# A change to a kernel

A Trainium2 kernel in Tile. Each change is traced through the code before it is run; then its result is given, and at the end why.

## The inputs

From the reference program:

~~~python
D_MODEL = 1024
BATCH = 1
SEQ = 256
DEPTH = 1
HEAD_DIM = 64
D_MIX = D_MODEL
MOBA_HEADS = (D_MIX // 2) // HEAD_DIM
NSA_HEADS = (D_MIX // 2) // HEAD_DIM
NSA_KV_GROUPS = 2
MOBA_BLOCK = 256
MOBA_TOPK = 3
MOBA_QCHUNK = 32
NSA_CMP_LEN = 32
NSA_CMP_STRIDE = 16
NSA_CMP_HIDDEN = 256
NSA_SLC_BLOCK = 64
NSA_SLC_TOPN = 16
NSA_WINDOW = 512
NSA_QCHUNK = 64
NSA_N_GATES = 3
REL_BUCKETS = 32
REL_MAX_EXACT = REL_BUCKETS // 2
REL_MAX_DIST = 128
N_BIAS_HEADS = MOBA_HEADS + NSA_HEADS
D_FF = 2816
RMS_EPS = 1e-6
PROJ_SIZES = (MOBA_HEADS * HEAD_DIM,) * 3 + (NSA_HEADS * HEAD_DIM,) + (NSA_KV_GROUPS * HEAD_DIM,) * 6 + (NSA_HEADS * NSA_N_GATES,)
D_IN_PROJ = sum(PROJ_SIZES)
PROJ_SPLITS = tuple(int(s) for s in np.cumsum(PROJ_SIZES)[:-1])
MIX_WIDTH = D_MODEL
PLE_DIM = 256
DA_WIDTH = MIX_WIDTH // 2
DA_HEADS = 4
DA_V_DIM = DA_WIDTH // DA_HEADS
DA_HEAD_DIM = DA_V_DIM // 2
ROT_DIM = DA_HEAD_DIM // 4
ROPE_THETA = 500000.0
Q_BLOCK = 128
HG_HEADS = 4
CHUNK = 64
def setup_inputs(seed=0):
    out = dict(first_inputs(seed))
    for name, value in second_inputs(seed + 1).items():
        if name != "x":
            out[name + "_2"] = value
    return out
def setup_inputs(seed=0):
    import zlib
    import numpy as np
    out = dict(_drawn_inputs(seed))
    spreads = {}
    factors = {'cmp_pos_k': 3.38,
     'lam_q1_2': 6.765,
     'lam_k1_2': 5.739,
     'lam_q2_2': 174.272,
     'hg_lb_gamma_2': 3.766,
     'hg_norm_g_2': 2.847,
     'ffn_conv_b_2': 6.377,
     'norm_ple_g_2': 21.254,
     'lam_k2_2': 64.0,
     'da_subln_g_2': 3.359,
     'norm_ffn_g_2': 2.862}
    for name, (base, spread) in spreads.items():
        noise = np.random.default_rng([zlib.crc32(name.encode()), seed]).standard_normal(out[name].shape)
        drawn = base * np.exp(spread * noise) if base else spread * noise
        out[name] = jnp.asarray(drawn.astype(out[name].dtype))
    for name, factor in factors.items():
        out[name] = (out[name] * factor).astype(out[name].dtype)
    return out
~~~

## The kernel

This version passes the check below. Parts that the changes do not touch are left out, as marked.

~~~python
import math
import numpy as np
import concourse.bacc as bacc
import concourse.bass as bass
import concourse.tile as tile
from concourse import mybir
from concourse.bass_utils import run_bass_kernel_spmd
F32 = mybir.dt.float32
F32R = mybir.dt.float32r
I32 = mybir.dt.int32
U8 = mybir.dt.uint8
AF = mybir.ActivationFunctionType
ALU = mybir.AluOpType
AX = mybir.AxisListType
PSUM = bass.MemoryType.PSUM
DRAM = bass.MemoryType.DRAM
P = 128
S = 256
D = 1024
KD = D // P
DFF = 2816
KF = DFF // P
NEG = -1e30
EPS = 1e-6
LATE = 3
NL, W_HD, W_HL, W_HX = 1, 2, 2, 1
SHARE = [5, 5, 5]
NG, NS, NT, NO = 4, 2, 1, 1
RM = 33
LEVELS = (1, 2, 4, 8, 16, 32, 64)
GAINS = ["norm_ffn1", "norm_mix", "norm_ffn2", "norm_final", "norm_mix_g_2", "norm_ffn_g_2", "norm_ple_g_2",
         "final_norm_g_2"]
C_GAIN = 0
C_CW = C_GAIN + 8 * len(GAINS)
C_CB = C_CW + 3 * KF
C_GAMMA = C_CB + KF
C_POS = C_GAMMA + 16
C_END = C_POS + 32
R_LAM = 0
R_SUB = 256
R_HGN = 384
R_FREQ = 512
R_END = 520
def _pieces(w):
    k, n = w.shape
    return np.ascontiguousarray(w.reshape(k // P, P, n // 256, 256).transpose(1, 2, 0, 3)).reshape(P, -1)
def _kt(w):
    k, n = w.shape
    return np.ascontiguousarray(w.reshape(k // P, P, n).transpose(1, 0, 2)).reshape(P, -1)
def _col(v):
    return np.asarray(v).reshape(-1, P).T
def _bucket(d):
    n = np.maximum(d, 0)
    nf = np.maximum(n, 1).astype(np.float32)
    large = 16 + (np.log(nf / np.float32(16)) / np.float32(math.log(8.0)) * np.float32(16)).astype(np.int32)
    return np.where(n < 16, n, np.minimum(large, 31))
def _onehot(d):
    r = np.where(d >= 0, _bucket(d), 32)
    return (np.arange(33)[:, None] == r[None, :]).astype(np.float32)
def _constants():
    ident = np.eye(P, dtype=np.float32)
    i = np.arange(512)
    oh = _onehot(255 - i)
    b, m = np.meshgrid(np.arange(16), np.arange(RM), indexing="ij")
    oh3 = _onehot((255 - (16 * m + b - 1)).reshape(-1))
# ... lines 66 to 75 left out
def _layout(inp):
    g = {k: np.asarray(v) for k, v in inp.items()}
    one = lambda n: g[n][0]
    a = {}
    a["xT"] = _kt(np.ascontiguousarray(g["x"][0].T))
    a["pT"] = _kt(np.ascontiguousarray(g["p_2"][0, 0].T))
    for n in ("w_ffn1_gate", "w_ffn1_up", "w_ffn1_down", "w_ffn2_gate", "w_ffn2_up", "w_ffn2_down",
              "w_ffn_gate_2", "w_ffn_up_2", "w_ffn_down_2", "w_in_2", "w_out_2", "w_ple_2", "w_ple_gate_2",
              "cmp_w1_k", "cmp_w1_v"):
        a[n] = _pieces(one(n))
# ... lines 86 to 96 left out
    cols = [_col(g[n].reshape(-1)) for n in GAINS]
    cols.append(one("ffn_conv_w_2").reshape(3, KF, P).transpose(2, 1, 0).reshape(P, -1))
    cols.append(_col(one("ffn_conv_b_2")))
    cols.append(g["hg_lb_gamma_2"].reshape(2, 2, 4, P).transpose(3, 0, 1, 2).reshape(P, 16))
    for n in ("cmp_pos_k", "cmp_pos_v"):
        cols.append(one(n).reshape(16, P).T)
    a["cols"] = np.concatenate(cols, 1)
    freq = np.float32(500000.0) ** (-np.arange(8, dtype=np.float32) / np.float32(8))
# ... lines 105 to 109 left out
class Net:
    def __init__(self, tc, I, out, tap=None):
        self.tc, self.nc, self.I, self.out = tc, tc.nc, I, out
        self.tap = tap or (lambda name, ap: None)
        self.npiece = 0
        self.lanes = []
        self.share = SHARE[0]
    def weave(self, gen):
        lane = [1, gen]
        self.lanes.append(lane)
        return lane
    def tick(self):
        for lane in list(self.lanes):
            lane[0] -= 1
            if lane[0] <= 0:
                self.advance(lane)
    def advance(self, lane):
        lane[0] = next(lane[1], None)
        if lane[0] is None:
            self.lanes.remove(lane)
    def finish(self, lane):
        while lane in self.lanes:
            self.advance(lane)
    def t2(self, name, dt=F32, cols=512):
        return self.p_t2.tile([P, cols], dt, tag="t2", name=name)
    def small(self, cols, name):
        return self.p_sm.tile([P, cols], F32, tag="small", name=name)
    def pg(self, name):
        return self.p_ps.tile([P, 512], F32, tag="g", name=name, bufs=NG)
    def pa(self, name, tag="s"):
        bufs = {"s": NS, "t": NT, "o": NO}[tag]
        return self.p_ps.tile([P, 512], F32, tag=tag, name=name, bufs=bufs)
    def piece(self, name, off, n=2048, parts=1):
        nc = self.nc
        raw = self.p_raw.tile([P, n], F32, tag="raw", name="raw")
        hi = self.p_hi.tile([P, n], F32R, tag="hi", name="hi")
        lo = self.p_lo.tile([P, n], F32R, tag="lo", name="lo")
        self.npiece += 1
        def load(a, b):
            nc.sync.dma_start(out=raw[:, a:b], in_=self.I[name][:, off + a:off + b])
        def split(a, b):
            nc.scalar.copy(hi[:, a:b], raw[:, a:b])
            cut = a + (b - a) * int(self.share) // 8 // 256 * 256
            if cut > a:
                nc.vector.tensor_sub(lo[:, a:cut], raw[:, a:cut], hi[:, a:cut].bitcast(F32))
            if cut < b:
                nc.gpsimd.tensor_sub(lo[:, cut:b], raw[:, cut:b], hi[:, cut:b].bitcast(F32))
        W = hi.rearrange("p (k c) -> p k c", c=256), lo.rearrange("p (k c) -> p k c", c=256)
        if parts == 0:
            return W, load, split
        for i in range(parts):
            load(i * n // parts, (i + 1) * n // parts)
            split(i * n // parts, (i + 1) * n // parts)
        return W
    def wide(self, name, j, parts=1):
        return self.piece(name, j * KD * 256, parts=parts)
    def mm3(self, ps, W, X, c0, k, kx, start, stop):
        wh, wl = W
        xh, xl = X
        mm = self.nc.tensor.matmul
        mm(ps, lhsT=wh[:, k, c0:c0 + P], rhs=xh[:, kx, :], start=start, stop=False)
        mm(ps, lhsT=wh[:, k, c0:c0 + P], rhs=xl[:, kx, :], start=False, stop=False)
        mm(ps, lhsT=wl[:, k, c0:c0 + P], rhs=xh[:, kx, :], start=False, stop=stop)
    def gemm_b(self, W, X, name, kt=KD, mid=None):
        ps = self.pg(name)
        for k in range(kt):
            if k == 5 and mid:
                next(mid)
            for m in range(2):
                self.mm3(ps[:, m * S:(m + 1) * S], W, X, m * P, k, k, k == 0 and m == 0, k == kt - 1 and m == 1)
            self.tick()
        return ps
    def gemm_a(self, W, X, name, kt=KD):
        ps = self.pg(name)
        mm = self.nc.tensor.matmul
        wh, wl = W
        xh, xl = X
        for k in range(kt):
            for tt in range(2):
                o = ps[:, tt * S:(tt + 1) * S]
                ts = slice(tt * P, (tt + 1) * P)
                mm(o, lhsT=xh[:, k, ts], rhs=wh[:, k, :], start=(k == 0 and tt == 0), stop=False)
                mm(o, lhsT=xh[:, k, ts], rhs=wl[:, k, :], start=False, stop=False)
                mm(o, lhsT=xl[:, k, ts], rhs=wh[:, k, :], start=False, stop=(k == kt - 1 and tt == 1))
            self.tick()
        return ps
    def next_in(self):
        xh = self.p_x.tile([P, KD, S], F32R, tag="xh", name="xh", bufs=1)
        xl = self.p_x.tile([P, KD, S], F32R, tag="xl", name="xl", bufs=1)
        return xh, xl
    def put_in(self, X, j, xj, gain):
        xh, xl = X
        g = self.gain(gain, j)
        self.nc.scalar.mul(xh[:, j, :], xj, g)
        self.nc.vector.scalar_tensor_tensor(xl[:, j, :], in0=xj, scalar=g, in1=xh[:, j, :].bitcast(F32),
                                            op0=ALU.mult, op1=ALU.subtract)
    def gain(self, name, j):
        c = C_GAIN + 8 * GAINS.index(name) + j
        return self.cols[:, c:c + 1]
    def sq_add(self, acc, xpair):
        nc = self.nc
        sq = self.t2("sq")
        nc.scalar.activation(sq, xpair, AF.Square)
        if acc is None:
            return sq
        r = self.t2("sqa")
        nc.vector.tensor_add(r, acc, sq)
        return r
    def sum_col(self, acc):
        pn = self.pa("pn", "t")
        acc = acc if isinstance(acc, list) else [acc]
        for n, a in enumerate(acc):
            for h in range(2):
                for tt in range(2):
                    self.nc.tensor.matmul(pn[:, tt:tt + 1], lhsT=a[:, h * S + tt * P:h * S + tt * P + P],
                                          rhs=self.ones[:, 0:1], start=h == 0 and n == 0 and tt == 0,
                                          stop=h == 1 and n == len(acc) - 1 and tt == 1)
        return pn
    def mean_col(self, acc, name):
        nc = self.nc
        pn = self.sum_col(acc)
        ms = self.small(2, name)
        nc.vector.tensor_scalar(ms, pn[:, 0:2], scalar1=1.0 / D, scalar2=EPS, op0=ALU.mult, op1=ALU.add)
        return ms
    def rsqrt(self, ms, n, name):
        r = self.small(n, name)
        self.nc.gpsimd.tensor_tensor(r, ms, self.mhalf[:, 0:n], op=ALU.pow)
        return r
    def bcast_ps(self, rc):
        nc = self.nc
        pb = self.pa("pb", "t")
        dg = self.p_w.tile([P, 2, P], F32, tag="dg", name="dg", bufs=1)
        nc.vector.tensor_mul(dg, self.ident[:, None, :].to_broadcast([P, 2, P]),
                             rc[:, :, None].to_broadcast([P, 2, P]))
        nc.tensor.matmul(pb[:, 0:S], lhsT=self.ones, rhs=dg.rearrange("p a b -> p (a b)"), start=True, stop=True)
        return pb
    def bcast(self, rc, name):
        nc = self.nc
        pb = self.bcast_ps(rc)
        rb = self.p_x.tile([P, 512], F32, tag="rb", name=name, bufs=2)
        nc.scalar.copy(rb.rearrange("p (a b) -> p a b", a=2), pb[:, None, 0:S].to_broadcast([P, 2, S]))
        return rb
    def norm(self, acc):
        rc = self.rsqrt(self.mean_col(acc(), "ms"), 2, "rc")
        yield
        yield rc, self.bcast(rc, "rb")
    def setup(self):
        nc, I = self.nc, self.I
        p = self.p_c
        self.x = self.p_x.tile([P, KD, S], F32, tag="x", name="x", bufs=1)
        self.cols = p.tile([P, C_END], F32, name="cols")
        nc.sync.dma_start(out=self.cols, in_=I["cols"])
        self.ones = p.tile([P, P], F32, name="ones")
        nc.vector.memset(self.ones, 1.0)
        self.mhalf = p.tile([P, 4], F32, name="mhalf")
        nc.vector.memset(self.mhalf, -0.5)
        warm = self.small(4, "warm")
        nc.scalar.activation(warm, self.mhalf, AF.Square)
    def setup_late(self):
        nc, I = self.nc, self.I
        p = self.p_c
        ld = nc.sync.dma_start
        cid = p.tile([P, 256], F32, name="cid")
        ld(out=cid, in_=I["c_ident"])
        self.ident, self.vmask = cid[:, 0:P], cid[:, P:256]
    def setup_rest(self):
        nc, I = self.nc, self.I
        p = self.p_c
        ld = nc.sync.dma_start
        self.rows = p.tile([P, R_END], F32, name="rows")
        ld(out=self.rows, in_=bass.AP(tensor=I["rows"].tensor, offset=I["rows"].offset, ap=[[0, P], [1, R_END]]))
        self.level = p.tile([P, len(LEVELS), 2, P], U8, name="level")
        self.w2 = p.tile([P, 2, 2, 64], F32, name="w2")
        ld(out=self.w2, in_=I["cmp_w2"].rearrange("p (e j c) -> p e j c", e=2, j=2))
        self.wg = p.tile([P, KD * 24], F32, name="wg")
        ld(out=self.wg, in_=I["w_in_g"])
    def setup_bias(self):
        nc, I = self.nc, self.I
        p = self.p_w
        rb = p.tile([33, 16], F32, tag="rbt", name="rbt", bufs=1)
        nc.vector.memset(rb[32:33, :], NEG)
        nc.sync.dma_start(out=rb[0:32, :], in_=I["rel_bias"])
        oh = [self.t2("oh") for _ in range(3)]
# ... lines 293 to 297 left out
        d1 = self.p_d.tile([16, 512], F32, name="d1")
        d3 = self.p_d.tile([8, 16 * RM], F32, name="d3")
        ps = self.pa("pbias")
# ... lines 301 to 311 left out
    def load_bias(self, pair):
        t = self.t2("toep")
        d = self.d1
        self.nc.sync.dma_start(out=t.rearrange("p (h c) -> p h c", h=2), in_=bass.AP(
            tensor=d.tensor, offset=d.offset + pair * 1024, ap=[[1, P], [512, 2], [1, S]]))
        return t
    def setup_rope(self):
        nc, I = self.nc, self.I
        p = self.p_c
        pi = p.tile([P, 2], I32, name="pi")
        nc.sync.dma_start(out=pi, in_=I["pos"])
        pf = p.tile([P, 2], F32, name="pf")
        nc.vector.tensor_copy(pf, pi)
        ang = p.tile([P, 16], F32, name="ang")
        for tt in range(2):
# ... lines 327 to 332 left out
        for shift in (0.25, 0.0):
            k = p.tile([P, 16], F32, name=f"kk{shift}")
            u = p.tile([P, 16], F32, name=f"uu{shift}")
            r = p.tile([P, 16], F32, name=f"rr{shift}")
# ... lines 337 to 345 left out
            s = p.tile([P, 2, 8], F32, name=f"cs{shift}")
            nc.scalar.activation(s.rearrange("p a b -> p (a b)"), r, AF.Sin)
            self.rope.append(s)
    def setup_small(self):
        nc = self.nc
        p = self.p_c
        pr = p.tile([P, 2, 64], F32, name="lampr")
        lam = self.rows[:, R_LAM:R_LAM + 256].rearrange("p (a b c) -> p a b c", a=2, b=2)
        nc.vector.tensor_mul(pr, lam[:, :, 0, :], lam[:, :, 1, :])
        sm = p.tile([P, 2], F32, name="lamsm")
        nc.vector.tensor_reduce(sm, pr, axis=AX.X, op=ALU.add)
        ex = p.tile([P, 2], F32, name="lamex")
        nc.scalar.activation(ex, sm, AF.Exp)
        nl = p.tile([P, 1], F32, name="nlam")
        nc.vector.tensor_sub(nl, ex[:, 1:2], ex[:, 0:1])
        self.nlam = p.tile([P, 1], F32, name="nlam2")
        nc.vector.tensor_scalar_sub(self.nlam, nl, 0.2)
        gm = self.cols[:, C_GAMMA:C_GAMMA + 16].rearrange("p (d e h) -> p d e h", d=2, e=2)
        m = p.tile([P, 2, 4], F32, name="gmax")
        nc.vector.tensor_max(m, gm[:, :, 0, :], gm[:, :, 1, :])
        e = p.tile([P, 2, 2, 4], F32, name="gexp")
# ... lines 367 to 369 left out
        s = p.tile([P, 2, 4], F32, name="gsum")
        nc.vector.tensor_add(s, e[:, 0], e[:, 1])
        nc.vector.reciprocal(s, s)
        self.lb = p.tile([P, 2, 4], F32, name="lb")
        nc.vector.tensor_mul(self.lb, e[:, 0], s)
        self.oml = p.tile([P, 2, 4], F32, name="oml")
# ... lines 376 to 381 left out
        self.subg = p.tile([P, P], F32, name="subg")
        nc.vector.tensor_scalar_mul(self.subg, self.rows[:, R_SUB:R_SUB + P], 1.0 - (0.8 - 0.6))
    def ffn(self, X, stat, wg, wu, wd, alpha, done, conv=False, first=None, aside=None):
# ... lines 385 to 388 left out
        late = 5
        def finish(c, pg, pu):
            t = self.t2("ft")
            nc.vector.tensor_mul(t, pg, rb)
            if conv:
                t = self.conv(t, c)
            sg = self.t2("fs")
            nc.scalar.activation(sg, t, AF.Gelu if conv else AF.Silu)
            sr = self.t2("fr")
            nc.gpsimd.tensor_mul(sr, sg, rb)
            h = self.t2("fh")
            nc.vector.tensor_mul(h, pu, sr)
            a, b = self.t2("hh", F32R), self.t2("hl", F32R)
            nc.scalar.copy(a, h)
            nc.gpsimd.tensor_sub(b, h, a.bitcast(F32))
            hh.append(a.rearrange("p (k t) -> p k t", k=2))
            hl.append(b.rearrange("p (k t) -> p k t", k=2))
        wait = []
        for c in range(KF // 2):
            parts = 2 if first and c < 3 else 1
            G, U = first if first and c == 0 else (self.wide(wg, c, parts), self.wide(wu, c, parts))
# ... lines 410 to 421 left out
            if rb is None:
                wait.append((c, pg, pu))
            else:
                finish(c, pg, pu)
            if c in (aside or {}):
                aside[c]()
        for mp in range(4):
            ps = self.pg("pdown")
            k = 0
            for n in (8, 8, 6):
                W = self.piece(wd, (mp * KF + k) * 256, n * 256)
                for i in range(n):
                    for m in range(2):
                        self.mm3(ps[:, m * S:(m + 1) * S], W, (hh[k // 2], hl[k // 2]), m * P, i, k % 2,
                                 k == 0 and m == 0, k == KF - 1 and m == 1)
                    k += 1
            done(mp, ps, alpha)
    def conv(self, a, c):
        nc = self.nc
        o = self.t2("fc")
        for m in range(2):
            j = 2 * c + m
            w = lambda i: self.cols[:, C_CW + 3 * j + i:C_CW + 3 * j + i + 1]
            am, om = a[:, m * S:(m + 1) * S], o[:, m * S:(m + 1) * S]
            nc.scalar.activation(om, am, AF.Identity, bias=self.cols[:, C_CB + j:C_CB + j + 1], scale=w(1))
# ... lines 447 to 451 left out
    def residual(self, gain):
        nc = self.nc
        def done(mp, ps, alpha):
            if mp == 0:
                done.X, done.acc = self.next_in(), None
            xp = self.x[:, 2 * mp:2 * mp + 2, :]
            xf = xp.rearrange("p a b -> p (a b)")
            if alpha == 1.0:
                nc.vector.tensor_add(xf, ps, xf)
            else:
                nc.vector.scalar_tensor_tensor(xf, in0=ps, scalar=alpha, in1=xf, op0=ALU.mult, op1=ALU.add)
            for j in range(2):
                self.put_in(done.X, 2 * mp + j, xp[:, j, :], gain)
            done.acc = self.sq_add(done.acc, xf)
        return done
    def out_proj(self, name, O, order, done, late=None):
        for r in range(2):
            js = (2 * r, 2 * r + 1)
            pcs = [self.wide(name, j) for j in js]
            pss = [self.pg("pout") for _ in js]
            head, tail = (order[:6], order[6:]) if r == 0 else ([], order)
            for n, k in enumerate(head):
                for W, ps in zip(pcs, pss):
                    for m in range(2):
                        self.mm3(ps[:, m * S:(m + 1) * S], W, O[k // 2], m * P, k, k % 2, n == 0 and m == 0, False)
            if late and r == 0:
                late()
            for j, W, ps in zip(js, pcs, pss):
                for n, k in enumerate(tail):
                    for m in range(2):
                        self.mm3(ps[:, m * S:(m + 1) * S], W, O[k // 2], m * P, k, k % 2, not head and n == 0 and m == 0,
                                 n == len(tail) - 1 and m == 1)
                done(j, ps, 1.0)
    def split(self, dst, src):
        self.nc.scalar.copy(dst[0], src)
        self.nc.vector.tensor_sub(dst[1], src, dst[0].bitcast(F32))
    def split_q(self, dst, i, po):
        v = [d[:, i, :].rearrange("p (a b) -> p a b", a=2) for d in dst]
        self.split(v, self.view(po, P - 1, [P, 2], [-1, P]))
    def attn_map(self, q, k, bias, gate=None):
        nc = self.nc
        s = self.pa("s_ps")
        nc.tensor.matmul(s[:, 0:P], lhsT=q[:, 0:P], rhs=k[:, 0:P], start=True, stop=True)
        nc.tensor.matmul(s[:, P:384], lhsT=q[:, P:S], rhs=k[:, 0:S], start=True, stop=True)
        lg = self.p_w.tile([P, 384], F32, tag="lg", name="lg", bufs=2)
        e = self.p_w.tile([P, 384], F32, tag="ee", name="ee", bufs=3)
        nm = self.small(2, "nm")
        den = self.small(2, "den")
        rng = (slice(0, P), slice(P, 384))
        for i, (sl, bs) in enumerate(zip(rng, (bias[:, P:S], bias[:, 0:S]))):
            nc.vector.tensor_tensor_reduce(lg[:, sl], s[:, sl], bs, op0=ALU.add, op1=ALU.min, scale=-1.0,
                                           scalar=1e20, accum_out=nm[:, i:i + 1])
            nc.scalar.activation(e[:, sl], lg[:, sl], AF.Exp, bias=nm[:, i:i + 1], scale=-1.0,
                                 accum_out=den[:, i:i + 1])
        nc.vector.reciprocal(den, den)
        for i, sl in enumerate(rng):
            if gate is None:
                nc.vector.tensor_scalar_mul(e[:, sl], e[:, sl], den[:, i:i + 1])
            else:
                nc.vector.tensor_scalar(e[:, sl], e[:, sl], scalar1=den[:, i:i + 1], scalar2=gate(i), op0=ALU.mult,
                                        op1=ALU.mult)
        pt = self.pa("pt_ps", "t")
        for i in range(3):
            nc.tensor.transpose(pt[:, i * P:(i + 1) * P], e[:, i * P:(i + 1) * P], self.ident)
        r = self.p_w.tile([P, 384], F32, tag="pt", name="pt", bufs=3)
        nc.vector.tensor_copy(r, pt[:, 0:384])
        return r
    def pv(self, po, v0, v1, pt, start, stop):
        nc = self.nc
        nc.tensor.matmul(po[:, 0:S], lhsT=v0, rhs=pt[:, 0:S], start=start, stop=False)
        nc.tensor.matmul(po[:, P:S], lhsT=v1, rhs=pt[:, S:384], start=False, stop=stop)
    def evac_b(self, ps, rb, name):
        t = self.t2(name)
        self.nc.vector.tensor_mul(t, ps, rb)
        return t.rearrange("p (a b) -> p a b", a=2)
    def evac_q(self, ps, rb, name):
        t = self.t2(name)
        self.nc.vector.scalar_tensor_tensor(
            self.view(t, P - 1, [P, 4], [-1, P]), in0=ps.rearrange("p (a b) -> p a b", a=4), scalar=0.125,
            in1=rb.rearrange("p (a b) -> p a b", a=4), op0=ALU.mult, op1=ALU.mult)
        return t.rearrange("p (a b) -> p a b", a=2)
    def evac_a(self, ps, rc, name):
        t = self.t2(name)
        for tt in range(2):
            self.nc.scalar.mul(t[:, tt * S:(tt + 1) * S], ps[:, tt * S:(tt + 1) * S], rc[:, tt:tt + 1])
        return t.rearrange("p (a b) -> p a b", a=2)
# ... lines 538 to 582 left out
    def mixer1(self, X, stat, done):
# ... lines 584 to 592 left out
        V = self.evac_a(pv, rc, "vsw")
        gh = self.p_w.tile([P, KD, 24], F32R, tag="gh", name="gh", bufs=1)
        gl = self.p_w.tile([P, KD, 24], F32R, tag="gl", name="gl", bufs=1)
# ... lines 596 to 608 left out
        for tt in range(2):
            nc.tensor.transpose(pt[:, tt * 24:tt * 24 + 24], gt[0:24, tt * P:(tt + 1) * P], self.ident[0:24, 0:24])
        gates = self.p_w.tile([P, 2, 24], F32, tag="gates", name="gates", bufs=1)
# ... lines 612 to 626 left out
        hv = self.compress(bv, "cmp_w1_v")
# ... lines 628 to 634 left out
        vbd = self.p_w.tile([P, 2, 64], F32, tag="vbd", name="vbd", bufs=1)
# ... lines 636 to 638 left out
        O = [(self.t2("oh", F32R).rearrange("p (a b) -> p a b", a=2), self.t2("ol", F32R).rearrange(
# ... lines 640 to 672 left out
    def cmp_weights(self, qb, kbd, gates):
        nc = self.nc
        bias = self.p_w.tile([P, 2, P], F32, tag="cbias", name="cbias", bufs=1)
        d = self.d3
        for tt in range(2):
# ... lines 678 to 683 left out
        for tt in range(2):
# ... lines 685 to 695 left out
        den = self.small(16, "cden")
        nc.vector.tensor_reduce(den, l3, axis=AX.X, op=ALU.add)
# ... lines 698 to 701 left out
        for tt in range(2):
# ... lines 703 to 705 left out
        for tt in range(2):
            nc.tensor.transpose(pt[:, tt * P:(tt + 1) * P], lg[:, tt * P:(tt + 1) * P], self.ident)
        r = self.p_w.tile([P, S], F32, tag="pcT", name="pcT", bufs=1)
        nc.vector.tensor_copy(r, pt[:, 0:S])
        return r
    def hgrn(self, ps_q, ps_f, ps_b, j, rb):
        nc = self.nc
        q = self.evac_b(ps_q, rb, "hq")
        sig = {}
        for d, ps in enumerate((ps_f, ps_b)):
            z = self.t2("hz")
            nc.vector.tensor_mul(z, ps, rb)
            for sg in (1, -1):
                t = self.t2("hs")
                nc.scalar.activation(t, z, AF.Sigmoid, scale=float(sg))
                sig[d, sg] = t.rearrange("p (a b) -> p a b", a=2)
        out = [None] * 2
        heads = [self.hgrn_head(q, sig, j, i, out) for i in range(2)]
        return out, heads
    def hgrn_head(self, q, sig, j, i, out):
        nc = self.nc
        if True:
            h = 2 * j + i
            F, K, Q = self.t2("hf"), self.t2("hk"), self.t2("hqq")
# ... lines 730 to 739 left out
            A = self.t2("hA")
            a3 = A.rearrange("p (s t) -> p s t", s=2)
            ad = self.view(A, 0, [384, 2], [1, P])
            yield W_HD
            pd = self.pa("hd_ps")
            for tt in range(2):
                ts = slice(tt * P, (tt + 1) * P)
# ... lines 747 to 749 left out
            T = F
            for li, L in enumerate(LEVELS):
# ... lines 752 to 755 left out
                kc = self.p_w.tile([P, S], F32, tag="kc", name="kc", bufs=4)
                nc.scalar.copy(kc.rearrange("p (a b c) -> p a b c", b=2, c=L), kv)
                yield W_HL
                pl = self.pa("hl_ps")
                for tt in range(2):
                    nc.tensor.matmul(pl[:, tt * P:(tt + 1) * P], lhsT=kc[:, tt * P:(tt + 1) * P],
                                     rhs=self.view(Q, S + tt * P, [2 * L, nb // 2], [L - S, 2], [1, L]),
                                     start=True, stop=True)
                nc.vector.copy_predicated(ad, self.level[:, li], pl[:, 0:S].rearrange("p (a b) -> p a b", a=2))
                nc.vector.tensor_mul(kv, kv, self.view(T, 1, [2, nb], [n - 1, 2], [0, L]))
                nc.vector.tensor_mul(qv, qv, self.view(T, n + 1, [2, nb], [-(n + 1), 2], [0, L]))
                if L < 64:
                    T2 = self.p_w.tile([P, S], F32, tag="hT", name="hT", bufs=2)
                    nc.vector.tensor_mul(T2[:, 0:n].rearrange("p (d a) -> p d a", d=2),
                                         self.view(T, 0, [n, 2], [2, nb]), self.view(T, 1, [n, 2], [2, nb]))
                    T = T2
            yield W_HX
            px = self.pa("hx_ps")
            nc.tensor.matmul(px[:, 0:P], lhsT=K[:, 0:P], rhs=Q[:, P:S], start=True, stop=True)
            nc.tensor.matmul(px[:, P:S], lhsT=K[:, S + P:512], rhs=Q[:, S:S + P], start=True, stop=True)
            nc.scalar.copy(self.view(A, P, [P, 2], [1, P]), px[:, 0:S].rearrange("p (a b) -> p a b", a=2))
            out[i] = a3
            yield 1
    @staticmethod
    def view(t, off, *dims):
        a = t[:, :]
        return bass.AP(tensor=a.tensor, offset=a.offset + off, ap=[list(a.ap[0])] + [list(d) for d in dims])
    def rope_in(self, t):
        nc = self.nc
        v = t.rearrange("p t (m d) -> p t m d", d=64)
        x1, x2 = v[:, :, :, 0:8], v[:, :, :, 8:16]
        cos, sin = (self.rope[i][:, :, None, :].to_broadcast([P, 2, 4, 8]) for i in range(2))
        a, b, c, d = (self.p_w.tile([P, 2, 4, 8], F32, tag=f"rp{i}", name=f"rp{i}", bufs=2) for i in range(4))
        nc.vector.tensor_mul(a, x1, cos)
        nc.vector.tensor_mul(b, x2, sin)
        nc.vector.tensor_mul(c, x2, cos)
        nc.vector.tensor_mul(d, x1, sin)
        nc.vector.tensor_sub(x1, a, b)
        nc.vector.tensor_add(x2, c, d)
    def heads_t(self, t, scale, name):
        nc = self.nc
        pt = self.pa("ht_ps", "t")
        for i in range(2):
            for tt in range(2):
                nc.tensor.transpose(pt[:, i * S + tt * P:i * S + tt * P + P], t[:, tt, i * P:(i + 1) * P], self.ident)
        r = self.t2(name)
        if scale == 1.0:
            nc.scalar.copy(r, pt)
        else:
            nc.scalar.mul(r, pt, scale)
        return r.rearrange("p (a b) -> p a b", a=2)
    def head_norm(self, po, scale, name):
        nc = self.nc
        sq = self.t2("hnsq")
        nc.scalar.activation(sq, po, AF.Square)
        ss = self.small(4, "hnss")
        nc.vector.tensor_reduce(ss, sq.rearrange("p (h c) -> p h c", h=4), axis=AX.X, op=ALU.add)
        nc.vector.tensor_scalar(ss, ss, scalar1=1.0 / P, scalar2=EPS, op0=ALU.mult, op1=ALU.add)
        rs = self.rsqrt(ss, 4, "hnrs")
        o = self.t2(name)
        o3 = o.rearrange("p (h c) -> p h c", h=4)
        nc.vector.tensor_mul(o3, po.rearrange("p (h c) -> p h c", h=4), rs[:, :, None].to_broadcast([P, 4, P]))
        nc.vector.tensor_mul(o3, o3, scale)
        return o
    def to_out(self, o, dst):
        nc = self.nc
        pt = self.pa("ot_ps", "t")
        for i in range(2):
            for tt in range(2):
                c = tt * S + i * P
                nc.tensor.transpose(pt[:, i * S + tt * P:i * S + tt * P + P], o[:, c:c + P], self.ident)
        self.split(dst, pt.rearrange("p (a b) -> p a b", a=2))
    def mixer2(self, X, stat, done):
        nc = self.nc
        self.share = SHARE[2]
        piece = lambda c: self.wide("w_in_2", c)
        O = [(self.t2("oh", F32R).rearrange("p (a b) -> p a b", a=2), self.t2("ol", F32R).rearrange(
            "p (a b) -> p a b", a=2)) for _ in range(4)]
        A = []
        def serial(chain):
            while chain:
                yield from chain.pop(0)
        chains, lanes = [[] for _ in range(NL)], []
        for j in range(2):
            pq = self.gemm_b(piece(6 + j), X, "phq")
            pf = self.gemm_b(piece(8 + j), X, "phf", mid=None if j else stat)
            if j == 0:
                rc, rb = next(stat)
            pb = self.gemm_b(piece(10 + j), X, "phb")
            a, heads = self.hgrn(pq, pf, pb, j, rb)
            A.append(a)
            for n, h in enumerate(heads):
                chains[n % NL].append(h)
                if j == 0 and n < NL:
                    lanes.append(self.weave(serial(chains[n])))
        gn = self.rows[:, None, R_HGN:R_HGN + P].to_broadcast([P, 4, P])
        sub = self.subg[:, None, :].to_broadcast([P, 4, P])
        dao = []
        for j in range(2):
            q = self.evac_a(self.gemm_a(piece(j), X, "pda"), rc, "da")
            self.rope_in(q)
            k = self.evac_a(self.gemm_a(piece(2 + j), X, "pda"), rc, "da")
            self.rope_in(k)
            q = self.heads_t(q, 0.125, "daT")
            dv = self.evac_a(self.gemm_a(piece(4 + j), X, "pdv"), rc, "dv")
            k = self.heads_t(k, 1.0, "daT")
            if j == 1:
                self.to_out(dao[0], O[0])
            po = self.pa("po", "o")
            for i in range(2):
                for tt in range(2):
                    self.diff_head(q[:, i, tt * P:(tt + 1) * P], k[:, i, :],
                                   [dv[:, st, i * P:(i + 1) * P] for st in range(2)],
                                   po[:, tt * S + i * P:tt * S + i * P + P])
            dao.append(self.head_norm(po, sub, "dao"))
        for j in range(2):
            hv = self.evac_a(self.gemm_a(piece(12 + j), X, "phv"), rc, "hv")
            pg = self.gemm_a(piece(14 + j), X, "phg")
            if j == 0:
                self.to_out(dao[1], O[1])
            else:
                self.to_out(hgo, O[2])
            sg = self.t2("hg")
            for tt in range(2):
                nc.scalar.activation(sg[:, tt * S:(tt + 1) * S], pg[:, tt * S:(tt + 1) * S], AF.Silu,
                                     scale=rc[:, tt:tt + 1])
            s4 = sg.rearrange("p (q c) -> p q c", c=P)
            nc.gpsimd.tensor_mul(s4, s4, gn)
            for lane in lanes:
                self.finish(lane)
            po = self.pa("po", "o")
            for tt in range(2):
                for i in range(2):
                    for st in range(2):
                        nc.tensor.matmul(po[:, tt * S + i * P:tt * S + i * P + P],
                                         lhsT=A[j][i][:, st, tt * P:(tt + 1) * P], rhs=hv[:, st, i * P:(i + 1) * P],
                                         start=st == 0, stop=st == 1)
            hgo = self.head_norm(po, s4, "hgo")
        for i in range(4):
            self.tap(f"o2_{i}", O[i][0].bitcast(F32))
        self.out_proj("w_out_2", O, [0, 1, 2, 3, 4, 5, 6, 7], done, lambda: self.to_out(hgo, O[3]))
    def diff_head(self, q, k, v, po):
        nc = self.nc
        nm, den = self.small(2, "dnm"), self.small(2, "dden")
        e = self.t2("de")
        for m in range(2):
            r = slice(m * 64, m * 64 + 64)
            s = self.pa("sd_ps")
            nc.tensor.matmul(s[:, 0:S], lhsT=q[r, :], rhs=k[r, :], start=True, stop=True)
            nc.vector.tensor_reduce(nm[:, m:m + 1], s[:, 0:S], axis=AX.X, op=ALU.max, negate=True)
            nc.scalar.activation(e[:, m * S:(m + 1) * S], s[:, 0:S], AF.Exp, bias=nm[:, m:m + 1],
                                 accum_out=den[:, m:m + 1])
        nc.vector.reciprocal(den, den)
        nc.vector.tensor_mul(den[:, 1:2], den[:, 1:2], self.nlam)
        w = self.p_w.tile([P, S], F32, tag="kc", name="dw", bufs=4)
        nc.vector.tensor_scalar_mul(w, e[:, 0:S], den[:, 0:1])
        nc.vector.scalar_tensor_tensor(w, in0=e[:, S:512], scalar=den[:, 1:2], in1=w, op0=ALU.mult, op1=ALU.add)
        pt = self.pa("dt_ps", "t")
        for i in range(2):
            nc.tensor.transpose(pt[:, i * P:(i + 1) * P], w[:, i * P:(i + 1) * P], self.ident)
        wt = self.p_w.tile([P, S], F32, tag="kc", name="dwt", bufs=4)
        nc.vector.tensor_copy(wt, pt[:, 0:S])
        for i in range(2):
            nc.tensor.matmul(po, lhsT=wt[:, i * P:(i + 1) * P], rhs=v[i], start=i == 0, stop=i == 1)
    def build(self, stop=None):
        nc, tc = self.nc, self.tc
        from contextlib import ExitStack
        with ExitStack() as es:
            pool = lambda name, bufs, **kw: es.enter_context(tc.tile_pool(name=name, bufs=bufs, **kw))
            self.p_c = pool("const", 1)
            self.p_raw = pool("raw", 3)
            self.p_hi = pool("hi", 4)
            self.p_lo = pool("lo", 4)
            self.p_x = pool("x", 1)
            self.p_t2 = pool("t2", 25)
            self.p_w = pool("work", 1)
            self.p_sm = pool("small", 16)
            self.p_ps = pool("ps", 4, space=PSUM)
            self.p_d = pool("dram", 1, space=DRAM)
            self.setup()
            X = self.next_in()
            G, U = (self.piece(n, 0, parts=0) for n in ("w_ffn1_gate", "w_ffn1_up"))
            for k0, n in ((0, 1), (1, 1), (2, 2), (4, 2), (6, 2)):
                c = slice(k0 * S, (k0 + n) * S)
                nc.sync.dma_start(out=self.x[:, k0:k0 + n, :].rearrange("p a b -> p (a b)"), in_=self.I["xT"][:, c])
                for _, load, split in (G, U):
                    load(c.start, c.stop)
                for k in range(k0, k0 + n):
                    self.put_in(X, k, self.x[:, k, :], "norm_ffn1")
                for _, load, split in (G, U):
                    split(c.start, c.stop)
            self.setup_late()
            acc = None
            for j in range(4):
                acc = self.sq_add(acc, self.x[:, 2 * j:2 * j + 2, :].rearrange("p a b -> p (a b)"))
            def late():
                self.setup_small()
                self.setup_rope()
            aside = {2: self.setup_rest, 3: self.setup_bias, 5: late}
            r1 = self.residual("norm_mix")
            self.ffn(X, self.norm(lambda: acc), "w_ffn1_gate", "w_ffn1_up", "w_ffn1_down", 0.5, r1, first=(G[0], U[0]),
                     aside=aside)
            self.tap("x1", self.x)
            r2 = self.residual("norm_ffn2")
            self.mixer1(r1.X, self.norm(lambda: r1.acc), r2)
            self.tap("x2", self.x)
            r3, stat3 = self.residual_final()
            self.ffn(r2.X, self.norm(lambda: r2.acc), "w_ffn2_gate", "w_ffn2_up", "w_ffn2_down", 0.5, r3)
            r4 = self.residual("norm_ffn_g_2")
            self.mixer2(r3.X, stat3(), r4)
            self.tap("x4", self.x)
            r5 = self.residual("norm_ple_g_2")
            self.ffn(r4.X, self.norm(lambda: r4.acc), "w_ffn_gate_2", "w_ffn_up_2", "w_ffn_down_2", 1.0, r5,
                     conv=True, aside={4: self.load_p})
            self.tap("x5", self.x)
            self.ple(r5.X, self.norm(lambda: r5.acc))
    def residual_final(self):
        nc = self.nc
        def done(mp, ps, alpha):
            if mp == 0:
                done.X, done.acc, done.accg = self.next_in(), None, None
            xg = self.x
            xp = self.t2("xf")
            nc.vector.scalar_tensor_tensor(xp, in0=ps, scalar=alpha,
                                           in1=xg[:, 2 * mp:2 * mp + 2, :].rearrange("p a b -> p (a b)"),
                                           op0=ALU.mult, op1=ALU.add)
            for j in range(2):
                nc.scalar.mul(xg[:, 2 * mp + j, :], xp[:, j * S:(j + 1) * S], self.gain("norm_final", 2 * mp + j))
                self.put_in(done.X, 2 * mp + j, xg[:, 2 * mp + j, :], "norm_mix_g_2")
            done.acc = self.sq_add(done.acc, xp)
            done.accg = self.sq_add(done.accg, xg[:, 2 * mp:2 * mp + 2, :].rearrange("p a b -> p (a b)"))
# ... lines 987 to 1004 left out
    def load_p(self):
        nc = self.nc
        pt = self.p_raw.tile([P, 512], F32, tag="raw", name="pT")
        nc.sync.dma_start(out=pt, in_=self.I["pT"])
        ph, pl = (self.p_w.tile([P, 512], F32R, tag=n, name=n, bufs=1) for n in ("ph", "pl"))
        nc.scalar.copy(ph, pt)
        nc.vector.tensor_sub(pl, pt, ph.bitcast(F32))
        self.Pm = (ph.rearrange("p (k t) -> p k t", k=2), pl.rearrange("p (k t) -> p k t", k=2))
    def ple(self, X, stat):
# ... lines 1014 to 1017 left out
        for j in range(4):
            W = (wh[:, 2 * j:2 * j + 2, :], wl[:, 2 * j:2 * j + 2, :])
# ... lines 1020 to 1024 left out
        for j in range(4):
            W = self.wide("w_ple_gate_2", j)
# ... lines 1027 to 1055 left out
        rb = self.p_x.tile([P, 512], F32, tag="rb", name="rbf", bufs=2)
# ... lines 1057 to 1066 left out
def kernel(**inputs):
    nc = bacc.Bacc("TRN2", target_bir_lowering=False, num_devices=1)
    a = _layout(inputs)
    aps = {k: nc.dram_tensor(f"in_{k}", v.shape, mybir.dt.from_np(v.dtype), kind="ExternalInput").ap()
           for k, v in a.items()}
    out = nc.dram_tensor("out", (P, KD * S), F32, kind="ExternalOutput").ap()
    with tile.TileContext(nc) as tc:
        Net(tc, aps, out).build()
    r = run_bass_kernel_spmd(nc, [{f"in_{k}": v for k, v in a.items()}], core_ids=[0])
    o = r.results[0]["out"].reshape(P, KD, S).transpose(2, 1, 0).reshape(1, S, D)
    return np.ascontiguousarray(o)
~~~

## The check

Each version is built for the chip and then run in the instruction-level simulator with its race detector on. The run must end, and the outputs must be finite and agree with the reference within bounds. A version can fail by a data race, a semaphore race, a deadlock, NaN or inf, wrong values, a read of memory that it has not written, or a refusal by the build. The simulator fills memory that was never written with NaN and refuses most reads of bytes that still belong to an earlier tile. Tile gives a tile its slot at its first write; tiles of one tag take their slots in the order in which the code first writes them, while other ready work may be reordered; a deadlock over slots is found when the kernel is built. The race detector takes semaphore waits and drains, with what follows from them, as order. Queue order serves between TensorE's matmuls and transposes, except in the row-tile case below; on another engine it does not order a compute instruction's write after an earlier compute instruction's read, whatever the distance. It also counts as data races, when nothing orders them, two engines on one PSUM bank and 32-partition quadrant, reads included; two matmuls from different row tiles of one tiling mode into one bank and quadrant; and two Pool instructions in which different Q7 cores both read or both write the same 16 partitions, the cores being counted from each operand's start partition. A wait on an engine's compute instruction covers its earlier compute instructions. Most reads of SBUF or PSUM bytes last written under another tensor's name are refused, padding included.

## Change 1, to the kernel above

~~~diff
--- before.py
+++ after.py
@@ -23,7 +23,8 @@
 NEG = -1e30
 EPS = 1e-6
 LATE = 3
-NL, W_HD, W_HL, W_HX = 1, 2, 2, 1
+NL, W_HD, W_HL, W_HX = 2, 3, 5, 2
+W_D = 4, 2, 2, 3, 3
 SHARE = [5, 5, 5]
 NG, NS, NT, NO = 4, 2, 1, 1
 RM = 33
@@ -112,24 +113,26 @@
         self.tc, self.nc, self.I, self.out = tc, tc.nc, I, out
         self.tap = tap or (lambda name, ap: None)
         self.npiece = 0
-        self.lanes = []
+        self.lanes = {}
         self.share = SHARE[0]
-    def weave(self, gen):
-        lane = [1, gen]
-        self.lanes.append(lane)
-        return lane
+    def weave(self, lane, *gens):
+        self.lanes.setdefault(lane, [1, []])[1].extend(gens)
     def tick(self):
-        for lane in list(self.lanes):
+        for lane in self.lanes.values():
             lane[0] -= 1
-            if lane[0] <= 0:
+            if lane[0] <= 0 and lane[1]:
                 self.advance(lane)
     def advance(self, lane):
-        lane[0] = next(lane[1], None)
-        if lane[0] is None:
-            self.lanes.remove(lane)
-    def finish(self, lane):
-        while lane in self.lanes:
-            self.advance(lane)
+        while lane[1]:
+            w = next(lane[1][0], None)
+            if w is not None:
+                lane[0] = w
+                return
+            lane[1].pop(0)
+    def finish(self, *names):
+        for n in names:
+            while self.lanes[n][1]:
+                self.advance(self.lanes[n])
     def t2(self, name, dt=F32, cols=512):
         return self.p_t2.tile([P, cols], dt, tag="t2", name=name)
     def small(self, cols, name):
@@ -464,23 +467,24 @@
                 self.put_in(done.X, 2 * mp + j, xp[:, j, :], gain)
             done.acc = self.sq_add(done.acc, xf)
         return done
-    def out_proj(self, name, O, order, done, late=None):
+    def out_proj(self, name, O, order, done, need=None):
         for r in range(2):
             js = (2 * r, 2 * r + 1)
             pcs = [self.wide(name, j) for j in js]
             pss = [self.pg("pout") for _ in js]
             head, tail = (order[:6], order[6:]) if r == 0 else ([], order)
+            def step(k, W, ps, start, stop):
+                if need:
+                    need(k)
+                for m in range(2):
+                    self.mm3(ps[:, m * S:(m + 1) * S], W, O[k // 2], m * P, k, k % 2, start and m == 0, stop and m == 1)
+                self.tick()
             for n, k in enumerate(head):
                 for W, ps in zip(pcs, pss):
-                    for m in range(2):
-                        self.mm3(ps[:, m * S:(m + 1) * S], W, O[k // 2], m * P, k, k % 2, n == 0 and m == 0, False)
-            if late and r == 0:
-                late()
+                    step(k, W, ps, n == 0, False)
             for j, W, ps in zip(js, pcs, pss):
                 for n, k in enumerate(tail):
-                    for m in range(2):
-                        self.mm3(ps[:, m * S:(m + 1) * S], W, O[k // 2], m * P, k, k % 2, not head and n == 0 and m == 0,
-                                 n == len(tail) - 1 and m == 1)
+                    step(k, W, ps, not head and n == 0, n == len(tail) - 1)
                 done(j, ps, 1.0)
     def split(self, dst, src):
         self.nc.scalar.copy(dst[0], src)
@@ -765,7 +769,7 @@
                 nc.vector.tensor_mul(kv, kv, self.view(T, 1, [2, nb], [n - 1, 2], [0, L]))
                 nc.vector.tensor_mul(qv, qv, self.view(T, n + 1, [2, nb], [-(n + 1), 2], [0, L]))
                 if L < 64:
-                    T2 = self.p_w.tile([P, S], F32, tag="hT", name="hT", bufs=2)
+                    T2 = self.p_w.tile([P, S], F32, tag="hT", name="hT", bufs=2 * NL)
                     nc.vector.tensor_mul(T2[:, 0:n].rearrange("p (d a) -> p d a", d=2),
                                          self.view(T, 0, [n, 2], [2, nb]), self.view(T, 1, [n, 2], [2, nb]))
                     T = T2
@@ -829,13 +833,11 @@
         nc = self.nc
         self.share = SHARE[2]
         piece = lambda c: self.wide("w_in_2", c)
-        O = [(self.t2("oh", F32R).rearrange("p (a b) -> p a b", a=2), self.t2("ol", F32R).rearrange(
-            "p (a b) -> p a b", a=2)) for _ in range(4)]
+        O = []
+        def to_out(o):
+            O.append(tuple(self.t2(n, F32R).rearrange("p (a b) -> p a b", a=2) for n in ("oh", "ol")))
+            self.to_out(o, O[-1])
         A = []
-        def serial(chain):
-            while chain:
-                yield from chain.pop(0)
-        chains, lanes = [[] for _ in range(NL)], []
         for j in range(2):
             pq = self.gemm_b(piece(6 + j), X, "phq")
             pf = self.gemm_b(piece(8 + j), X, "phf", mid=None if j else stat)
@@ -845,12 +847,9 @@
             a, heads = self.hgrn(pq, pf, pb, j, rb)
             A.append(a)
             for n, h in enumerate(heads):
-                chains[n % NL].append(h)
-                if j == 0 and n < NL:
-                    lanes.append(self.weave(serial(chains[n])))
+                self.weave(f"h{n % NL}", h)
         gn = self.rows[:, None, R_HGN:R_HGN + P].to_broadcast([P, 4, P])
         sub = self.subg[:, None, :].to_broadcast([P, 4, P])
-        dao = []
         for j in range(2):
             q = self.evac_a(self.gemm_a(piece(j), X, "pda"), rc, "da")
             self.rope_in(q)
@@ -859,41 +858,55 @@
             q = self.heads_t(q, 0.125, "daT")
             dv = self.evac_a(self.gemm_a(piece(4 + j), X, "pdv"), rc, "dv")
             k = self.heads_t(k, 1.0, "daT")
-            if j == 1:
-                self.to_out(dao[0], O[0])
-            po = self.pa("po", "o")
-            for i in range(2):
-                for tt in range(2):
-                    self.diff_head(q[:, i, tt * P:(tt + 1) * P], k[:, i, :],
-                                   [dv[:, st, i * P:(i + 1) * P] for st in range(2)],
-                                   po[:, tt * S + i * P:tt * S + i * P + P])
-            dao.append(self.head_norm(po, sub, "dao"))
+            self.weave("d", self.diff_pair(q, k, dv, sub, to_out))
         for j in range(2):
             hv = self.evac_a(self.gemm_a(piece(12 + j), X, "phv"), rc, "hv")
             pg = self.gemm_a(piece(14 + j), X, "phg")
-            if j == 0:
-                self.to_out(dao[1], O[1])
-            else:
-                self.to_out(hgo, O[2])
             sg = self.t2("hg")
             for tt in range(2):
                 nc.scalar.activation(sg[:, tt * S:(tt + 1) * S], pg[:, tt * S:(tt + 1) * S], AF.Silu,
                                      scale=rc[:, tt:tt + 1])
             s4 = sg.rearrange("p (q c) -> p q c", c=P)
             nc.gpsimd.tensor_mul(s4, s4, gn)
-            for lane in lanes:
-                self.finish(lane)
-            po = self.pa("po", "o")
-            for tt in range(2):
-                for i in range(2):
-                    for st in range(2):
-                        nc.tensor.matmul(po[:, tt * S + i * P:tt * S + i * P + P],
-                                         lhsT=A[j][i][:, st, tt * P:(tt + 1) * P], rhs=hv[:, st, i * P:(i + 1) * P],
-                                         start=st == 0, stop=st == 1)
-            hgo = self.head_norm(po, s4, "hgo")
-        for i in range(4):
-            self.tap(f"o2_{i}", O[i][0].bitcast(F32))
-        self.out_proj("w_out_2", O, [0, 1, 2, 3, 4, 5, 6, 7], done, lambda: self.to_out(hgo, O[3]))
+            self.weave("d", self.hgrn_out(A[j], hv, s4, to_out))
+        self.finish(*(f"h{n}" for n in range(NL)))
+        def need(k):
+            while len(O) <= k // 2:
+                self.advance(self.lanes["d"])
+        self.out_proj("w_out_2", O, [0, 1, 2, 3, 4, 5, 6, 7], done, need)
+    def hgrn_out(self, A, hv, gate, to_out):
+        nc = self.nc
+        po = self.pa("po", "o")
+        for tt in range(2):
+            for i in range(2):
+                for st in range(2):
+                    nc.tensor.matmul(po[:, tt * S + i * P:tt * S + i * P + P], lhsT=A[i][:, st, tt * P:(tt + 1) * P],
+                                     rhs=hv[:, st, i * P:(i + 1) * P], start=st == 0, stop=st == 1)
+        o = self.head_norm(po, gate, "hgo")
+        yield W_D[4]
+        to_out(o)
+        yield 1
+    def diff_pair(self, q, k, dv, sub, to_out):
+        po = self.pa("po", "o")
+        prev = None
+        for i, tt in ((0, 0), (0, 1), (1, 0), (1, 1), (2, 0)):
+            head = None
+            if i < 2:
+                head = self.diff_head(q[:, i, tt * P:(tt + 1) * P], k[:, i, :],
+                                      [dv[:, st, i * P:(i + 1) * P] for st in range(2)],
+                                      po[:, tt * S + i * P:tt * S + i * P + P])
+                next(head)
+                yield W_D[0]
+            if prev:
+                next(prev)
+                yield W_D[1]
+                next(prev, None)
+                yield W_D[2]
+            prev = head
+        o = self.head_norm(po, sub, "dao")
+        yield W_D[3]
+        to_out(o)
+        yield 1
     def diff_head(self, q, k, v, po):
         nc = self.nc
         nm, den = self.small(2, "dnm"), self.small(2, "dden")
@@ -907,14 +920,16 @@
                                  accum_out=den[:, m:m + 1])
         nc.vector.reciprocal(den, den)
         nc.vector.tensor_mul(den[:, 1:2], den[:, 1:2], self.nlam)
-        w = self.p_w.tile([P, S], F32, tag="kc", name="dw", bufs=4)
-        nc.vector.tensor_scalar_mul(w, e[:, 0:S], den[:, 0:1])
+        w = e[:, 0:S]
+        nc.vector.tensor_scalar_mul(w, w, den[:, 0:1])
         nc.vector.scalar_tensor_tensor(w, in0=e[:, S:512], scalar=den[:, 1:2], in1=w, op0=ALU.mult, op1=ALU.add)
+        yield
         pt = self.pa("dt_ps", "t")
         for i in range(2):
             nc.tensor.transpose(pt[:, i * P:(i + 1) * P], w[:, i * P:(i + 1) * P], self.ident)
         wt = self.p_w.tile([P, S], F32, tag="kc", name="dwt", bufs=4)
         nc.vector.tensor_copy(wt, pt[:, 0:S])
+        yield
         for i in range(2):
             nc.tensor.matmul(po, lhsT=wt[:, i * P:(i + 1) * P], rhs=v[i], start=i == 0, stop=i == 1)
     def build(self, stop=None):
@@ -927,7 +942,7 @@
             self.p_hi = pool("hi", 4)
             self.p_lo = pool("lo", 4)
             self.p_x = pool("x", 1)
-            self.p_t2 = pool("t2", 25)
+            self.p_t2 = pool("t2", 24)
             self.p_w = pool("work", 1)
             self.p_sm = pool("small", 16)
             self.p_ps = pool("ps", 4, space=PSUM)
~~~

### Trace

1. The diff in order.
- Constants: `NL` 1→2, `W_HD, W_HL, W_HX` become 3, 5, 2, and `W_D` is new.
- Lanes: `self.lanes` becomes a dict of `[count, [generators]]`. `weave`, `tick`, `advance` and `finish` are rewritten.
- `out_proj`: `late` becomes `need(k)`; a closure `step` adds `self.tick()`. It touches two "g" banks.
- `hT`: bufs 2→`2 * NL` = 4.
- `mixer2`: `O` fills as results appear; difference attention and the hgrn output go to lane "d". It touches tags "t2", "kc", "small" and PSUM "s", "t", "o".
- `hgrn_out` and `diff_pair` are new generators; `diff_head` becomes one with two bare yields and scales in place in `e`.
- `p_t2`: 25→24 slots.

2. Lane code. `weave` starts a lane at 1, so the first `tick` brings it to 0 and advances it. An empty lane's count goes negative, and `lane[0] <= 0 and lane[1]` skips it. `advance` takes `next(lane[1][0], None)`; an ended generator is popped and the next one starts in the same call. All lane yields are nonzero integers. `diff_head` yields None, but only `diff_pair` consumes it, with `next(head)` and `next(prev)`. Can the dict change while `tick` iterates? `weave` runs only in the body of `mixer2`, never in a generator. Closed.

3. `diff_pair` by hand.
- (0,0): head a runs to its first yield; `prev` is None; `prev` = a.
- (0,1): head b runs to its first yield, then a transposes and writes `wt`, yields, and does its two matmuls; `prev` = b.
- (1,0) and (1,1): likewise.
- (2,0): `head` stays None, no index of 2 is evaluated, and the last head finishes.

`head_norm(po, ...)` follows all four quarters. Each head's two matmuls into its quarter of `po` are adjacent in one step: `start=i == 0, stop=i == 1`. By the Trainium skill's PSUM page a start clears the bits of the whole bank but not its data, so finished quarters keep their sums and no open sum is split. The values hold.

4. Does `hgrn_out` meet `A[i]` still None? Ticks are counted from the start of `j == 1`. A head takes about 3 + 7·5 + 2 + 1 = 41 ticks, so heads of j=0 end near 41 and of j=1 near 82. Pair 0 is woven at tick 48 and lasts 4 + 3·8 + 4 + 3 + 1 = 36, to about 84. Pair 1 goes from there to about 120. The gemms give 24 + 48 + 32 = 104 ticks, and then `self.finish(*(f"h{n}" for n in range(NL)))` drains both lanes. `hgrn_out` stands behind both pairs, so `A` is filled in either case.

5. Order of `O`. Lane "d" is serial: pair 0, pair 1, hgrn 0, hgrn 1, giving indices 0 to 3 as in the old code. `O.append(...)` and `self.to_out(o, O[-1])` are in one call, so when `need(k)` sees `len(O) > k // 2` the writes have been issued. `need(7)` needs four entries and exactly four are made; the loop ends. The generator left at `yield 1` holds no instructions. `O[k // 2]` is read only after `need(k)`.

6. PSUM. "g": out_proj holds two of four banks, and advancing lane "d" takes none. "s" (2): `sd_ps`, `hl_ps` and `hx_ps` are each written and read inside one step; `hd_ps` has its readers in omitted lines before the loop that follows. "t" (1): `dt_ps` is copied to `wt` before the yield, and `ot_ps` is split inside `to_out`. "o" (1): `head_norm` makes both reads of `po` before its caller yields, and the next `po` belongs to a later generator. Row tiles: `q[r, :]` uses rows 0–63 and 64–127, with a separate `s` tile for each `m`. A reused bank passes through its DVE and ACT readers, on which Tile waits. No two row tiles meet unordered.

7. Work tags. "kc" (4): each hgrn lane carries one `kc` over a yield, and "d" carries at most one `dwt`, since `next(prev, None)` consumes it before another is written: 3 live. "hT": T and T2 per lane, two lanes, 4 of 4. During `finish("h0")`, h1 may hold one tile while h0 makes many; is that a rotation deadlock? Slots come from a free pool, as the ffn shows, where `hh` tiles stay live while others pass through the same tag. Closed.

8. `w = e[:, 0:S]` is scaled in place. `tensor_scalar_mul(w, w, den)` has output identical to input, not shifted, so the overlap warning on the VectorE page (partial overlap with two ports) does not apply. `scalar_tensor_tensor` reads columns S:512 and writes 0:S; both halves were written by the two `activation` calls. The transposes read `w`, bytes of the same tile `de`, which lives until then. `nm` and `den` end before the first yield, so "small" does not grow.

9. t2 in `mixer2` with 24 slots. At tick 24: K, Q, A of two heads (6), plus `hq` and four sigmoids (5) and a `hz`: 12. Near tick 41: two A, five inputs, eight new F/K/Q/A, three or so of the da tiles: about 18. Near 72–82: two A, six of K/Q/A, pair 0 with two `de` (5), pair 1 (3), a da transient, then `hv` and head_norm's: about 20. At 104: four A, two `hv`, two `hg`, five of pair 1, two of `O`: 15. All below 24. `hgrn_head`'s omitted lines may add short-lived tiles.

10. t2 in the ffn. Eleven pairs of hh/hl make 22 live to the last down projection. `residual` at mp=1 then wants acc, sq and sqa: 25 against 24. Does this deadlock? `sqa` waits for a slot, but the matmuls of mp=2 and mp=3 need only weight pieces and "g" banks and may be reordered ahead; their end frees hh.

11. `residual_final` is harder: at mp=1 acc and accg fill 24, and `xf`, which evacuates `ps`, must wait. Held banks are then mp 1, 2 and 3: three of four. mp=3 still completes and frees hh, after which `xf` goes on. In the old version the same place wanted 26 of 25 at `sq` and relied on the same reordering, so the way out is one already in use. No cycle arises.

12. Space. `hT` adds 2 × 1,024 bytes per partition, and t2 gives up one tile of 512 × 4 = 2,048 bytes. The sum is unchanged.

13. Left out: `mixer1`, and the omitted parts of `hgrn_head`, `conv` and `residual_final`. Whether `mixer1` passes a late callback or needs 25 slots is not shown; its hunks are untouched, and ticks there find no lanes.

14. Weighing. No printed line yields a fault. The riskiest change is the t2 cut, where `xf` waits on hh tiles; it is closed by the "g" banks, of which mp 1, 2 and 3 hold three of four, and by the independence of the later `mm3` calls. Next is the late reading of `A[i]`, closed by the serial lane "d" and `finish`. The forecast is a pass.

Verdict before the run: it passes the check (chance of passing: 86 in 100).

### Result

The version passed the check.

## Why change 1 passed

A near version deadlocked:

~~~text
DeadlockException: Deadlock detected!
Tile hT_6478 (needed by I-6479, InstTensorTensor from kernel.py::769) is waiting for a slot of tag 'hT' (without tag= or offset=, a tile's tag is its name) of pool 'work' (bufs=2); all of that tag's slots are held by hT_6428, hT_6438.
Tile phv_7450 (needed by I-7451, InstMatmult from kernel.py::191) is waiting for a slot of tag 'g' of pool 'ps' (bufs=4); all of that tag's slots are held by pda_7029, pda_7138, pdv_6818, pdv_7234.
[cut]
~~~

From that version to this one (the hunks that bear on the fault; 11 others are left out):

~~~diff
--- before.py
+++ after.py
@@ -766,5 +770,5 @@
                 nc.vector.tensor_mul(qv, qv, self.view(T, n + 1, [2, nb], [-(n + 1), 2], [0, L]))
                 if L < 64:
-                    T2 = self.p_w.tile([P, S], F32, tag="hT", name="hT", bufs=2)
+                    T2 = self.p_w.tile([P, S], F32, tag="hT", name="hT", bufs=2 * NL)
                     nc.vector.tensor_mul(T2[:, 0:n].rearrange("p (d a) -> p d a", d=2),
                                          self.view(T, 0, [n, 2], [2, nb]), self.view(T, 1, [n, 2], [2, nb]))
~~~

The place that could most easily have broken is the `hT` tag under two woven lanes. A head carries `T` over `yield W_HL`. On resuming it multiplies `kv` and `qv` by `T` and then writes `T2` while reading `T`, so the old tile is free only after the new one has a slot. With `NL` at 2, one lane's write needs its own `T`, its `T2` and the other lane's parked `T`: three slots in code order. `bufs=2 * NL` gives four.

The near version kept `bufs=2`. Its `NL` line is not printed, but a single lane fits in two slots. Its message shows the shortage: hT_6478, needed by I-6479, waits while hT_6428 and hT_6438 hold both slots. These are likely the two lanes' current `T` tiles. One is read by the waiting write itself; the other is released only by the other lane's later `T2` write. The phv_7450 wait on tag "g" is likely a consequence. The near version differs in many other lines, but the message names this tag.

The rule comes from the message and the code: a tile keeps its slot until its last access, here a read. In the kernel before the change, `NL` of 1 made two slots enough.

On a chip. No chip run of this version is shown, and a pass in the simulator leaves that open.

The trace in hindsight. The forecast was right. Step 7 decided it: it compared `hT` with four slots and tested a parked second lane. Its count "4 of 4" is a safe upper bound rather than the need: `T2`'s write is the last read of `T` within one resume, so code order needs 3 of 4. The other recounts agree: 41 ticks a head, 36 a pair, 104 gemm ticks, 22 hh/hl tiles, and 2,048 bytes added against 2,048 removed. Steps 10 and 11 relied on reordering past a waiting t2 tile; the pass settles that 24 slots suffice. Steps 6 and 9 rested partly on left-out lines of `hgrn_head`, and step 9's totals are estimates.

To carry over. When a change raises the number of woven generators, count for each tag the tiles parked over a yield in every lane, plus the new tile whose write reads the old one, and compare that with `bufs`.
